# A change to a kernel

A Trainium2 kernel in Tile. Each change is traced through the code before it is run; then its result is given, and at the end why.

## The inputs

From the reference program:

~~~python
D_MODEL = 1024
BATCH = 1
SEQ = 256
DEPTH = 2
N_MIXERS = 2
N_CONV_LAYERS = (DEPTH + 1) // 2
N_ATTN_LAYERS = DEPTH // 2
N_HEADS = 16
HEAD_DIM = D_MODEL // N_HEADS
MOBA_BLOCK = 256
MOBA_TOP_K = 3
Q_CHUNK = 64
CONV_WIDTH = 31
D_FF = 4 * D_MODEL
N_MOD = 6
EPS = 1e-6
kernel_name = "hybrid_conv_moba_adaln_trunk"
_drawn_inputs = setup_inputs
def setup_inputs(seed: int = 0) -> dict:
    key = jax.random.key(seed)
    ks = iter(jax.random.split(key, 32))
    nrm = lambda shape, s: jax.random.normal(next(ks), shape, jnp.float32) * s
    D = D_MODEL
    return {
        "x": nrm((BATCH, SEQ, D), 1.0),
        "c": nrm((BATCH, D), 1.0),
        "ada_w": nrm((DEPTH, D, N_MOD * D), 0.5 * D ** -0.5),
        "ada_b": nrm((DEPTH, N_MOD * D), 0.02),
        "mix_norm_g": 1.0 + nrm((DEPTH, D), 0.1),
        "mlp_norm_g": 1.0 + nrm((DEPTH, D), 0.1),
        "conv_w_in": nrm((N_CONV_LAYERS, D, 2 * D), D ** -0.5),
        "conv_b_in": nrm((N_CONV_LAYERS, 2 * D), 0.02),
        "conv_dw": nrm((N_CONV_LAYERS, CONV_WIDTH, D), CONV_WIDTH ** -0.5),
        "conv_dw_b": nrm((N_CONV_LAYERS, D), 0.02),
        "conv_ln_g": 1.0 + nrm((N_CONV_LAYERS, D), 0.1),
        "conv_ln_b": nrm((N_CONV_LAYERS, D), 0.02),
        "conv_w_out": nrm((N_CONV_LAYERS, D, D), D ** -0.5),
        "conv_b_out": nrm((N_CONV_LAYERS, D), 0.02),
        "attn_w_qkv": nrm((N_ATTN_LAYERS, D, 3 * D), D ** -0.5),
        "attn_q_norm_g": 1.0 + nrm((N_ATTN_LAYERS, HEAD_DIM), 0.1),
        "attn_k_norm_g": 1.0 + nrm((N_ATTN_LAYERS, HEAD_DIM), 0.1),
        "attn_w_o": nrm((N_ATTN_LAYERS, D, D), D ** -0.5),
        "mlp_w1": nrm((DEPTH, D, D_FF), D ** -0.5),
        "mlp_w2": nrm((DEPTH, D_FF, D), D_FF ** -0.5),
    }
def setup_inputs(seed=0):
    import zlib
    import numpy as np
    out = dict(_drawn_inputs(seed))
    spreads = {}
    factors = {'conv_b_in': 8.0,
     'conv_dw_b': 7.632,
     'conv_ln_b': 8.0,
     'conv_b_out': 8.0,
     'attn_q_norm_g': 8.0,
     'attn_k_norm_g': 6.435}
    for name, (base, spread) in spreads.items():
        noise = np.random.default_rng([zlib.crc32(name.encode()), seed]).standard_normal(out[name].shape)
        drawn = base * np.exp(spread * noise) if base else spread * noise
        out[name] = __import__('jax').numpy.asarray(drawn.astype(out[name].dtype))
    for name, factor in factors.items():
        out[name] = (out[name] * factor).astype(out[name].dtype)
    return out
~~~

## The kernel

This version passes the check below. Lines that stand in the diff are not repeated here, as marked.

~~~python
from contextlib import ExitStack
import concourse.bass as bass
import concourse.tile as tile
from concourse import mybir
from concourse.masks import make_identity
from concourse._compat import with_exitstack
F32 = mybir.dt.float32
F32R = mybir.dt.float32r
I32 = mybir.dt.int32
AF = mybir.ActivationFunctionType
OP = mybir.AluOpType
AX = mybir.AxisListType
P = 128
S = 256
D = 1024
KT = D // P
FF = 4096
H = 16
DH = 64
TAPS = 31
# ... lines 21 to 27 stand in the diff
    nc = tc.nc
    sy, act, dve, pool, pe = nc.sync, nc.scalar, nc.vector, nc.gpsimd, nc.tensor
    const = ctx.enter_context(tc.tile_pool(name="const", bufs=1))
    wp = ctx.enter_context(tc.tile_pool(name="wp", bufs=3))
# ... lines 32 to 90 stand in the diff
    dve.memset(onesD, 1.0 / D)
    hsel = const.tile([P, 2], F32, name="hsel")
    dve.memset(hsel, 0.0)
    for h in range(2):
        dve.memset(hsel[h * DH:(h + 1) * DH, h:h + 1], 1.0 / DH)
    sel = const.tile([P, 32], F32, name="sel")
# ... lines 97 to 109 stand in the diff
    gm = const.tile([P, 2, 2, KT], F32, name="gm")
    def rsqrt(v, n):
        y = small.tile([P, 16], F32, name="rsq_y", tag="rsq_y")[:, :n]
        t = small.tile([P, 16], F32, name="rsq_t", tag="rsq_t")[:, :n]
        i = small.tile([P, 16], I32, name="rsq_i", tag="rsq_i")[:, :n]
        dve.tensor_scalar(i, v.bitcast(I32), 1, None, op0=OP.logical_shift_right)
        dve.tensor_scalar(y.bitcast(I32), i, -1.0, float(0x5F3759DF), op0=OP.mult, op1=OP.add)
        for _ in range(3):
            dve.tensor_mul(t, y, y)
# ... lines 119 to 246 stand in the diff
        wh, wl = split(r)
        for j in range(2):
            i = 2 * kp + j
            h = cp.tile([P, S], F32, name="h", bufs=3)
            dve.tensor_scalar(h, xnT[:, i, :], gm[:, 0, 0, i:i + 1], mod[:, 0, 0, i:i + 1], op0=OP.mult, op1=OP.add)
            act.copy(xh[:, i, :S], h)
# ... lines 253 to 267 stand in the diff
            for a in range(2):
                o = 256 * k + P * a
# ... lines 270 to 283 stand in the diff
    for n, i in enumerate(order):
        dve.tensor_sub(vT[:, i, :], vT[:, i, :], mps[:, :S])
        sq = cp.tile([P, S], F32, name="sq", bufs=3)
        act.activation(sq, vT[:, i, :], AF.Square)
        for t in range(2):
            pe.matmul(vps[:, t:t + 1], sq[:, t * P:(t + 1) * P], onesD[:, 0:1], start=(n == 0 and t == 0),
                      stop=(n == KT - 1), skip_group_check=True)
    vv = small.tile([P, 2], F32, name="vv")
    dve.tensor_scalar(vv, vps[:, :2], EPS, None, op0=OP.add)
    rl = rsqrt(vv, 2)
# ... lines 294 to 302 stand in the diff
    for i in range(KT):
        dve.tensor_mul(vT[:, i, :], vT[:, i, :], rps[:, :S])
        act.activation(vT[:, i, :], vT[:, i, :], AF.Silu, bias=V("ln_b", i), scale=V("ln_g", i))
        dve.tensor_copy(yh[:, i, :], vT[:, i, :])
        dve.tensor_sub(yl[:, i, :], vT[:, i, :], yh[:, i, :].bitcast(F32))
    def norm_prep(l, m, i, acc):
        if i == 0:
            act.activation(acc, xT[:, i, :], AF.Square)
        else:
            q = work.tile([P, S], F32, name="nsq")
            act.activation(q, xT[:, i, :], AF.Square)
            dve.tensor_add(acc, acc, q)
        g = gm[:, l, m, i:i + 1]
        act.activation(xh[:, i, :S], xT[:, i, :], AF.Copy, scale=g)
        dve.scalar_tensor_tensor(xl[:, i, :S], xT[:, i, :], g, xh[:, i, :S].bitcast(F32), op0=OP.mult, op1=OP.subtract)
    def norm_shift(l, v):
        sh = mod[:, l, v, :]
        act.copy(xh[:, :, S], sh)
        dve.tensor_sub(xl[:, :, S], sh, xh[:, :, S].bitcast(F32))
    def norm_scale(acc):
        ps = aux("nss")
        for t in range(2):
            pe.matmul(ps[:, t:t + 1], acc[:, t * P:(t + 1) * P], onesD[:, 0:1], start=True, stop=True)
        v = small.tile([P, 2], F32, name="nv")
        dve.tensor_scalar(v, ps[:, :2], EPS, None, op0=OP.add)
        r = rsqrt(v, 2)
        ps = aux("nrs")
# ... lines 330 to 366 stand in the diff
                    for k in range(KT):
# ... lines 368 to 397 stand in the diff
                                             op0=OP.mult, op1=OP.add)
                    if l == 0:
                        norm_prep(1, 0, n, acc)
                if l == 1:
                    po = aux("ot")
                    for j in range(2):
                        for t in range(2):
                            pe.transpose(po[:, t * 256 + j * P:t * 256 + (j + 1) * P],
                                         xT[:, 2 * b + j, t * P:(t + 1) * P], ident)
                    o = mp.tile([P, 512], F32, name="ot", bufs=2)
                    act.copy(o, po)
# ... lines 409 to 422 stand in the diff
        pool.iota(dist[:, 128:384], pattern=[[1, 256]], base=-128, channel_multiplier=-1,
                  allow_small_or_imprecise_dtypes=True)
# ... lines 425 to 492 stand in the diff
                        o = 256 * k + P * j
                        mm3(ps[:, :NE], wh[:, o:o + P], wl[:, o:o + P], xh[:, k, :], xl[:, k, :],
                            start=(k == 0), stop=(k == KT - 1))
# ... lines 496 to 505 stand in the diff
_OUTS = [((1, 256, 1024), "float32")]
def kernel(**inputs):
    import numpy as np
    import concourse.bacc as bacc
    from concourse.bass_utils import run_bass_kernel_spmd
    nc = bacc.Bacc("TRN2", target_bir_lowering=False, num_devices=1)
    arrays, args = {}, []
    for name in _INS:
        a = np.ascontiguousarray(inputs[name])
        arrays[f"in_{name}_dram"] = a
        args.append(nc.dram_tensor(f"in_{name}_dram", a.shape, mybir.dt.from_np(a.dtype), kind="ExternalInput").ap())
    for i, (shape, dtype) in enumerate(_OUTS):
        args.append(nc.dram_tensor(f"out_{i}_dram", shape, mybir.dt.from_np(np.dtype(dtype)), kind="ExternalOutput").ap())
    with tile.TileContext(nc) as tc:
        trunk(tc, *args)
    r = run_bass_kernel_spmd(nc, [arrays], core_ids=[0])
    return r.results[0]["out_0_dram"]
~~~

## The check

Each version is built for the chip and then run in the instruction-level simulator with its race detector on. The run must end, and the outputs must be finite and agree with the reference within bounds. A version can fail by a data race, a semaphore race, a deadlock, NaN or inf, wrong values, a read of memory that it has not written, or a refusal by the build. The simulator fills memory that was never written with NaN and refuses most reads of bytes that still belong to an earlier tile. Tile gives a tile its slot at its first write; tiles of one tag take their slots in the order in which the code first writes them, while other ready work may be reordered; a deadlock over slots is found when the kernel is built. The race detector takes semaphore waits and drains, with what follows from them, as order. Queue order serves between TensorE's matmuls and transposes, except in the row-tile case below; on another engine it does not order a compute instruction's write after an earlier compute instruction's read, whatever the distance. It also counts as data races, when nothing orders them, two engines on one PSUM bank and 32-partition quadrant, reads included; two matmuls from different row tiles of one tiling mode into one bank and quadrant; and two Pool instructions in which different Q7 cores both read or both write the same 16 partitions, the cores being counted from each operand's start partition. A wait on an engine's compute instruction covers its earlier compute instructions. Most reads of SBUF or PSUM bytes last written under another tensor's name are refused, padding included.

## Change 1, to the kernel above

~~~diff
--- before.py
+++ after.py
@@ -21,7 +21,7 @@
 EPS = 1e-6
 NE = S + 2
 POOL_KT = 3
-PE_CONV = (2, 3, 4, 5, 6, 7)
+PE_CONV = (3, 4, 5, 6, 7)
 @with_exitstack
 def trunk(ctx, tc, x, c, ada_w, ada_b, mix_g, mlp_g, w_in, b_in, dw, dw_b, ln_g, ln_b, w_out, b_out,
           w_qkv, qn_g, kn_g, w_o, w1, w2, out):
@@ -32,59 +32,56 @@
     work = ctx.enter_context(tc.tile_pool(name="work", bufs=3))
     small = ctx.enter_context(tc.tile_pool(name="small", bufs=4))
     mmp = ctx.enter_context(tc.tile_pool(name="mmp", bufs=4, space=bass.MemoryType.PSUM))
-    axp = ctx.enter_context(tc.tile_pool(name="axp", bufs=4, space=bass.MemoryType.PSUM))
+    axp = ctx.enter_context(tc.tile_pool(name="axp", bufs=3, space=bass.MemoryType.PSUM))
     dram = ctx.enter_context(tc.tile_pool(name="dram", bufs=2, space=bass.MemoryType.DRAM))
     def aux(name):
         return axp.tile([P, 512], F32, name=name, tag="ax")
+    def aux1(name):
+        return axp.tile([P, 512], F32, name=name, tag="a1", bufs=1)
     def mm_bank(name):
         return mmp.tile([P, 512], F32, name=name, tag="mm")
     cctx = ExitStack()
     cp = cctx.enter_context(tc.tile_pool(name="conv", bufs=1))
     sctx = ExitStack()
     sp = sctx.enter_context(tc.tile_pool(name="start", bufs=1))
-    xt = sp.tile([P, 2, D], F32, name="xt")
-    sy.dma_start(xt, x[0].rearrange("(t p) d -> p t d", p=P))
-    rows = const.tile([P, P], F32, name="rows")
-    VEC = {}
-    at = 0
-    def put(name, ap, n):
-        nonlocal at
-        act.dma_start(rows[at:at + n, :], ap)
-        VEC[name] = at
-        at += n
-    put("c", c[0].rearrange("(n p) -> n p", p=P), 8)
-    put("mix", mix_g.rearrange("l (n p) -> (l n) p", p=P), 16)
-    put("mlp", mlp_g.rearrange("l (n p) -> (l n) p", p=P), 16)
-    put("b_in", b_in[0].rearrange("(n p) -> n p", p=P), 16)
-    put("dw_b", dw_b[0].rearrange("(n p) -> n p", p=P), 8)
-    put("ln_g", ln_g[0].rearrange("(n p) -> n p", p=P), 8)
-    put("ln_b", ln_b[0].rearrange("(n p) -> n p", p=P), 8)
-    put("b_out", b_out[0].rearrange("(n p) -> n p", p=P), 8)
-    for nm, ap in (("qn", qn_g), ("kn", kn_g)):
-        VEC[nm] = at
-        for h in range(2):
-            act.dma_start(rows[at:at + 1, h * DH:(h + 1) * DH], ap)
-        at += 1
-    nrow = at
-    brow = const.tile([96, P], F32, name="brow")
-    act.dma_start(brow, ada_b.rearrange("l (n p) -> (l n) p", p=P))
     ident = const.tile([P, P], F32, name="ident")
     make_identity(nc, ident)
-    vec = const.tile([P, nrow], F32, name="vec")
-    pv = aux("pv")
-    pe.transpose(pv[:, :nrow], rows[:nrow, :], ident[:nrow, :nrow])
-    dve.tensor_copy(vec, pv[:, :nrow])
+    VEC, cols = {}, {}
+    def v128(ap):
+        return ap.rearrange("l (n p) -> (l n) p", p=P)
+    def stage(name, parts):
+        rows = sp.tile([P, P], F32, name=name + "r")
+        at = 0
+        for nm, ap, n in parts:
+            if ap.shape[-1] == P:
+                act.dma_start(rows[at:at + n, :], ap)
+            else:
+                for h in range(2):
+                    act.dma_start(rows[at:at + 1, h * DH:(h + 1) * DH], ap)
+            VEC[nm] = (name, at)
+            at += n
+        return rows[:at]
+    def stage_t(name, rows):
+        n = rows.shape[0]
+        ps = aux1("vt")
+        pe.transpose(ps[:, :n], rows, ident[:n, :n])
+        cols[name] = const.tile([P, n], F32, name=name)
+        dve.tensor_copy(cols[name], ps[:, :n])
     def V(name, i=0, n=1):
-        return vec[:, VEC[name] + i:VEC[name] + i + n]
+        t, at = VEC[name]
+        return cols[t][:, at + i:at + i + n]
+    rows_a = stage("va", [("c", v128(c), 8)])
+    warm = small.tile([P, 1], F32, name="warm")
+    dve.memset(warm, 0.0)
+    act.activation(warm, warm, AF.Sigmoid)
+    rows_b = stage("vb", [("mix", v128(mix_g), 16), ("adab", v128(ada_b), 96)])
     cond = const.tile([P, KT, 32], F32, name="cond")
     dve.memset(cond, 0.0)
+    stage_t("va", rows_a)
     csig = small.tile([P, KT], F32, name="csig")
     act.activation(csig, V("c", 0, KT), AF.Sigmoid)
     dve.tensor_mul(cond[:, :, 0], V("c", 0, KT), csig)
-    adab = const.tile([P, 96], F32, name="adab")
-    pb = aux("pb")
-    pe.transpose(pb[:, :96], brow, ident[:96, :96])
-    dve.tensor_copy(adab, pb[:, :96])
+    stage_t("vb", rows_b)
     ones1 = const.tile([P, 1], F32, name="ones1")
     dve.memset(ones1, 1.0)
     onesD = const.tile([P, P], F32, name="onesD")
@@ -97,13 +94,11 @@
     dve.tensor_add(sel, ident[:, 0:32], ident[:, 32:64])
     dve.tensor_add(sel, sel, ident[:, 64:96])
     dve.tensor_add(sel, sel, ident[:, 96:128])
-    gqk = const.tile([P, 1], F32, name="gqk")
-    dve.scalar_tensor_tensor(gqk, V("qn"), DH ** -0.5, V("kn"), op0=OP.mult, op1=OP.mult)
     xT = const.tile([P, KT, S], F32, name="xT")
     xh = const.tile([P, KT, NE], F32R, name="xh")
     xl = const.tile([P, KT, NE], F32R, name="xl")
-    pool.memset(xh.bitcast(F32), 0.0)
-    pool.memset(xl.bitcast(F32), 0.0)
+    pool.memset(xh[:, :, S:].bitcast(F32), 0.0)
+    pool.memset(xl[:, :, S:].bitcast(F32), 0.0)
     rs_ext = const.tile([P, NE], F32, name="rs_ext")
     dve.memset(rs_ext, 1.0)
     mod = const.tile([P, 2, 6, KT], F32, name="mod")
@@ -119,128 +114,145 @@
             dve.scalar_tensor_tensor(t, t, -0.5, v, op0=OP.mult, op1=OP.mult)
             dve.scalar_tensor_tensor(y, t, 1.5, y, op0=OP.add, op1=OP.mult)
         return y
+    def raw():
+        return wp.tile([P, 2048], F32, name="raw", bufs=5)
     def load(src):
-        r = wp.tile([P, 2048], F32, name="raw", bufs=5)
+        r = raw()
         sy.dma_start(r, src)
         return r
-    def split(r):
+    def split(r, pool_kt=POOL_KT):
         wh = wp.tile([P, 2048], F32R, name="wh")
         wl = wp.tile([P, 2048], F32R, name="wl")
         act.copy(wh, r)
-        m = 256 * (8 - POOL_KT)
+        m = 256 * (8 - pool_kt)
         dve.tensor_sub(wl[:, :m], r[:, :m], wh[:, :m].bitcast(F32))
         pool.tensor_tensor(wl[:, m:], r[:, m:], wh[:, m:].bitcast(F32), op=OP.subtract)
         return wh, wl
     def wview(w, a):
         return w.rearrange("p (a b) -> p a b", a=a)
+    def kmajor(src):
+        return src.rearrange("(k p) n -> p k n", p=P)
     def mm3(ps, wh, wl, ah, al, start, stop, **kw):
         pe.matmul(ps, wh, ah, start=start, stop=False, **kw)
         pe.matmul(ps, wh, al, start=False, stop=False, **kw)
         pe.matmul(ps, wl, ah, start=False, stop=stop, **kw)
-    def ada_cols(ps, l, col):
-        r = load(ada_w[l, :, col:col + 256].rearrange("(k p) n -> p k n", p=P))
-        rv = wview(r, KT)
-        for k in range(KT):
-            g = k % 4
-            pe.matmul(ps[32 * g:32 * g + 32, :], cond[:, k, :], rv[:, k, :], start=(k < 4), stop=(k >= 4),
-                      tile_position=(0, 32 * g), skip_group_check=True)
-    def ada_part(l, vs, i0):
-        ps = aux("ada")
-        for n, v in enumerate(vs):
-            ada_cols(ps[:, 256 * n:256 * n + 256], l, v * D + (i0 + (2 * n if len(set(vs)) == 1 else 0)) * P)
-        rs = work.tile([P, 512], F32, name="ada_s", bufs=2)
-        act.copy(rs, ps)
-        return rs
     def ada_finish(l, v, i0, rs):
         n = rs.shape[1] // P
-        ps = aux("adac")
+        ps = aux1("adac")
         for i in range(n):
             pe.matmul(ps[:, i:i + 1], rs[:, i * P:(i + 1) * P], ones1, start=True, stop=True)
         m = mod[:, l, v, i0:i0 + n]
-        dve.tensor_add(m, ps[:, :n], adab[:, 48 * l + 8 * v + i0:48 * l + 8 * v + i0 + n])
+        dve.tensor_add(m, ps[:, :n], V("adab", 48 * l + 8 * v + i0, n))
         if v in (1, 4):
             g = V("mix" if v == 1 else "mlp", 8 * l + i0, n)
             dve.scalar_tensor_tensor(gm[:, l, v // 4, i0:i0 + n], m, 1.0, g, op0=OP.add, op1=OP.mult)
-    def ada_half(l, v, half):
-        rs = ada_part(l, (v, v), 4 * half)
-        ada_finish(l, v, 4 * half, rs)
-    ssq = small.tile([P, 2], F32, name="ssq0")
-    junk = sp.tile([P, D], F32, name="junk")
-    for t in range(2):
-        act.activation(junk, xt[:, t], AF.Square, accum_out=ssq[:, t:t + 1])
-    v0 = small.tile([P, 2], F32, name="v0")
-    dve.tensor_scalar(v0, ssq, 1.0 / D, EPS, op0=OP.mult, op1=OP.add)
-    r0 = rsqrt(v0, 2)
-    xn = sp.tile([P, 2, D], F32, name="xn")
-    for t in range(2):
-        dve.tensor_scalar(xn[:, t], xt[:, t], r0[:, t:t + 1], None, op0=OP.mult)
+    def ada_pe(l, parts):
+        ps = aux("ada")
+        for n, (v, q) in enumerate(parts):
+            r = wview(load(kmajor(ada_w[l, :, v * D + q * 256:v * D + (q + 1) * 256])), KT)
+            for k in range(KT):
+                g = k % 4
+                pe.matmul(ps[32 * g:32 * g + 32, 256 * n:256 * n + 256], cond[:, k, :], r[:, k, :], start=(k < 4),
+                          stop=(k >= 4), tile_position=(0, 32 * g), skip_group_check=True)
+        rs = work.tile([P, 512], F32, name="ada_s", bufs=2)
+        act.copy(rs, ps)
+        for n, (v, q) in enumerate(parts):
+            ada_finish(l, v, 2 * q, rs[:, 256 * n:256 * n + 256])
+    dve_acc = {}
+    def ada_dve(l, v, q):
+        r = wview(load(kmajor(ada_w[l, :, v * D + q * 256:v * D + (q + 1) * 256])), KT)
+        if q % 2 == 0:
+            dve_acc[l, v] = work.tile([P, 512], F32, name="ada_a", bufs=2)
+        a = dve_acc[l, v][:, 256 * (q % 2):256 * (q % 2) + 256]
+        dve.tensor_scalar(a, r[:, 0, :], cond[:, 0, 0:1], None, op0=OP.mult)
+        for k in range(1, KT):
+            dve.scalar_tensor_tensor(a, r[:, k, :], cond[:, k, 0:1], a, op0=OP.mult, op1=OP.add)
+        if q % 2 == 1:
+            ada_finish(l, v, 2 * (q - 1), dve_acc[l, v])
     xnT = cp.tile([P, KT, S], F32, name="xnT")
-    for i in range(0, KT, 2):
-        for src, dst, cpy in ((xn, xnT, act.copy), (xt, xT, dve.tensor_copy)):
+    dq = cp.tile([P, KT, 32], F32, name="dq")
+    dwT = cp.tile([P, KT, TAPS], F32, name="dwT")
+    vT = cp.tile([P, KT, S], F32, name="vT")
+    def start_x():
+        xt = sp.tile([P, 2, D], F32, name="xt")
+        sy.dma_start(xt, x[0].rearrange("(t p) d -> p t d", p=P))
+        ssq = small.tile([P, 2], F32, name="ssq0")
+        junk = sp.tile([P, D], F32, name="junk")
+        for t in range(2):
+            act.activation(junk, xt[:, t], AF.Square, accum_out=ssq[:, t:t + 1])
+        v0 = small.tile([P, 2], F32, name="v0")
+        dve.tensor_scalar(v0, ssq, 1.0 / D, EPS, op0=OP.mult, op1=OP.add)
+        r0 = rsqrt(v0, 2)
+        for i in range(0, KT, 2):
             ps = aux("xtp")
             for j in range(2):
                 for t in range(2):
-                    pe.transpose(ps[:, j * S + t * P:j * S + (t + 1) * P],
-                                 src[:, t, (i + j) * P:(i + j + 1) * P], ident)
-            cpy(dst[:, i:i + 2, :].rearrange("p a b -> p (a b)"), ps)
-    Dr = sp.tile([32, KT, P], F32, name="Dr")
-    pool.memset(Dr, 0.0)
-    for g in range(4):
-        for j in range(4):
-            n = 8 if j < 3 else 7
-            pool.dma_start(Dr[8 * g:8 * g + n, :, 32 * j:32 * j + 32],
-                           dw[0, j:j + 4 * (n - 1) + 1:4, :].rearrange("q (i c) -> q i c", c=P)[:, :, 32 * g:32 * g + 32])
-    dwn = 8 - len(PE_CONV)
-    dwr = sp.tile([TAPS, D], F32, name="dwr")
-    pool.dma_start(dwr, dw[0])
-    dq = cp.tile([P, KT, 32], F32, name="dq")
-    ps = aux("dqp")
-    for i in range(KT):
-        pe.matmul(ps[:, 32 * i:32 * i + 32], Dr[:, i, :], ident[:32, :32], start=True, stop=True)
-    dve.tensor_copy(dq.rearrange("p a b -> p (a b)"), ps[:, :256])
-    dwT = cp.tile([P, KT, TAPS], F32, name="dwT")
-    ps = aux("dwp")
-    for i in range(KT):
-        pe.transpose(ps[:, TAPS * i:TAPS * (i + 1)], dwr[:, i * P:(i + 1) * P], ident[:TAPS, :TAPS])
-    dve.tensor_copy(dwT.rearrange("p a b -> p (a b)"), ps[:, :KT * TAPS])
-    vT = cp.tile([P, KT, S], F32, name="vT")
-    mean_ps = [None]
-    nconv = [0]
+                    pe.transpose(ps[:, j * S + t * P:j * S + (t + 1) * P], xt[:, t, (i + j) * P:(i + j + 1) * P], ident)
+            act.copy(xT[:, i:i + 2, :].rearrange("p a b -> p (a b)"), ps)
+        ps = aux("r0b")
+        for t in range(2):
+            pe.transpose(ps[:, t * P:(t + 1) * P], r0[:, t:t + 1].to_broadcast([P, P]), ident)
+        for i in range(KT):
+            dve.tensor_mul(xnT[:, i, :], xT[:, i, :], ps[:, :S])
+    def conv_consts():
+        Dr = sp.tile([32, KT, P], F32, name="Dr")
+        pool.memset(Dr, 0.0)
+        for g in range(4):
+            for j in range(4):
+                n = 8 if j < 3 else 7
+                src = dw[0, j:j + 4 * (n - 1) + 1:4, :].rearrange("q (i c) -> q i c", c=P)
+                pool.dma_start(Dr[8 * g:8 * g + n, :, 32 * j:32 * j + 32], src[:, :, 32 * g:32 * g + 32])
+        dwr = sp.tile([TAPS, D], F32, name="dwr")
+        pool.dma_start(dwr, dw[0])
+        ps = aux1("dqp")
+        for i in range(KT):
+            pe.matmul(ps[:, 32 * i:32 * i + 32], Dr[:, i, :], ident[:32, :32], start=True, stop=True)
+        dve.tensor_copy(dq.rearrange("p a b -> p (a b)"), ps[:, :256])
+        ps = aux1("dwp")
+        for i in range(KT):
+            pe.transpose(ps[:, TAPS * i:TAPS * (i + 1)], dwr[:, i * P:(i + 1) * P], ident[:TAPS, :TAPS])
+        dve.tensor_copy(dwT.rearrange("p a b -> p (a b)"), ps[:, :KT * TAPS])
+    UT = {}
     def conv_tile(i, psa, psg):
         sg = cp.tile([P, S], F32, name="sg", bufs=3)
         act.activation(sg, psg, AF.Sigmoid, bias=V("b_in", 8 + i))
-        u = cp.tile([P, 288], F32, name="u", bufs=3)
+        if i in PE_CONV:
+            u = cp.tile([P, 288], F32, name="u", bufs=3)
+        else:
+            u = cp.tile([P, 288], F32, name=f"u{i}")
         pool.memset(u[:, 0:TAPS - 1], 0.0)
         dve.scalar_tensor_tensor(u[:, TAPS - 1:TAPS - 1 + S], psa, V("b_in", i), sg, op0=OP.add, op1=OP.mult)
-        v = vT[:, i, :]
-        if i in PE_CONV:
-            du = dram.tile([P, 288], F32, name="du")
-            sy.dma_start(du[:, :286], u[:, :286])
-            G = cp.tile([P, 4, 284], F32, name="G", bufs=2)
-            for j in range(4):
-                w = 284 if j < 3 else 283
-                sy.dma_start(G[32 * j:32 * j + 32, :, :w], du.rearrange("(g c) x -> c g x", g=4)[:, :, j:j + w])
-            W = cp.tile([P, 4, 8, 32], F32, name="W", bufs=2)
-            pool.tensor_tensor(W, dq[:, i].rearrange("p (g q) -> p g q", g=4)[:, :, :, None].to_broadcast([P, 4, 8, 32]),
-                               sel[:, None, None, :].to_broadcast([P, 4, 8, 32]), op=OP.mult)
-            pool.memset(G[96:128, :, 283:284], 0.0)
-            ps = aux("cv")
-            for q in range(8):
-                for g in range(4):
-                    pe.matmul(ps[32 * g:32 * g + 32, :S], W[:, g, q, :], G[:, g, 4 * q:4 * q + S],
-                              start=(q == 0), stop=(q == 7), tile_position=(0, 32 * g))
-            act.activation(v, ps[:, :S], AF.Identity, bias=V("dw_b", i))
-        else:
-            dve.tensor_scalar(v, u[:, 0:S], dwT[:, i, 0:1], V("dw_b", i), op0=OP.mult, op1=OP.add)
-            for t in range(1, TAPS):
-                dve.scalar_tensor_tensor(v, u[:, t:t + S], dwT[:, i, t:t + 1], v, op0=OP.mult, op1=OP.add)
-    sctx.close()
+        if i not in PE_CONV:
+            UT[i] = u
+            return
+        du = dram.tile([P, 288], F32, name="du")
+        sy.dma_start(du[:, :286], u[:, :286])
+        G = cp.tile([P, 4, 284], F32, name="G", bufs=2)
+        pool.memset(G[96:128, :, 283:284], 0.0)
+        for j in range(4):
+            w = 284 if j < 3 else 283
+            sy.dma_start(G[32 * j:32 * j + 32, :, :w], du.rearrange("(g c) x -> c g x", g=4)[:, :, j:j + w])
+        W = cp.tile([P, 4, 8, 32], F32, name="W", bufs=2)
+        pool.tensor_tensor(W, dq[:, i].rearrange("p (g q) -> p g q", g=4)[:, :, :, None].to_broadcast([P, 4, 8, 32]),
+                           sel[:, None, None, :].to_broadcast([P, 4, 8, 32]), op=OP.mult)
+        ps = aux("cv")
+        for q in range(8):
+            for g in range(4):
+                pe.matmul(ps[32 * g:32 * g + 32, :S], W[:, g, q, :], G[:, g, 4 * q:4 * q + S],
+                          start=(q == 0), stop=(q == 7), tile_position=(0, 32 * g))
+        act.activation(vT[:, i, :], ps[:, :S], AF.Identity, bias=V("dw_b", i))
+    def conv_dve(i):
+        u, v = UT[i], vT[:, i, :]
+        dve.tensor_scalar(v, u[:, 0:S], dwT[:, i, 0:1], V("dw_b", i), op0=OP.mult, op1=OP.add)
+        for t in range(1, TAPS):
+            dve.scalar_tensor_tensor(v, u[:, t:t + S], dwT[:, i, t:t + 1], v, op0=OP.mult, op1=OP.add)
     banks = [mm_bank("ci") for _ in range(4)]
+    half = [b[:, j * S:(j + 1) * S] for b in banks for j in range(2)]
     for kp in range(4):
-        rs = ada_part(0, (1, 0), 2 * kp)
-        ada_finish(0, 1, 2 * kp, rs[:, 0:256])
-        ada_finish(0, 0, 2 * kp, rs[:, 256:512])
-        r = wp.tile([P, 2048], F32, name="raw", bufs=5)
+        ada_pe(0, ((1, kp), (0, kp)))
+        if kp == 0:
+            start_x()
+        r = raw()
         for j in range(2):
             sy.dma_start(r[:, 1024 * j:1024 * j + 1024].rearrange("p (a n) -> p a n", a=2),
                          w_in[0, (2 * kp + j) * P:(2 * kp + j + 1) * P, :].rearrange("p (a n) -> p a n", a=2)[:, :, :512])
@@ -253,15 +265,23 @@
             dve.tensor_sub(xl[:, i, :S], h, xh[:, i, :S].bitcast(F32))
             for n in range(8):
                 o = 1024 * j + n * P
-                mm3(banks[n // 2][:, (n % 2) * S:(n % 2 + 1) * S], wh[:, o:o + P], wl[:, o:o + P],
-                    xh[:, i, :S], xl[:, i, :S], start=(i == 0 and n % 2 == 0), stop=(i == KT - 1), skip_group_check=True)
+                mm3(half[n], wh[:, o:o + P], wl[:, o:o + P], xh[:, i, :S], xl[:, i, :S],
+                    start=(i == 0 and n % 2 == 0), stop=(i == KT - 1), skip_group_check=True)
+    conv_consts()
+    rows_c = stage("vc", [("b_in", v128(b_in), 16), ("dw_b", v128(dw_b), 8), ("ln_g", v128(ln_g), 8),
+                          ("ln_b", v128(ln_b), 8), ("b_out", v128(b_out), 8), ("mlp", v128(mlp_g), 16),
+                          ("qn", qn_g, 1), ("kn", kn_g, 1)])
+    stage_t("vc", rows_c)
+    sctx.close()
+    gqk = const.tile([P, 1], F32, name="gqk")
+    dve.scalar_tensor_tensor(gqk, V("qn"), DH ** -0.5, V("kn"), op0=OP.mult, op1=OP.mult)
     for i in range(4):
-        conv_tile(i, banks[i // 2][:, (i % 2) * S:(i % 2 + 1) * S], banks[2 + i // 2][:, (i % 2) * S:(i % 2 + 1) * S])
+        conv_tile(i, half[i], half[4 + i])
     for i in range(4, 8):
-        r = wp.tile([P, 2048], F32, name="raw", bufs=5)
+        r = raw()
         for a in range(2):
             sy.dma_start(r.rearrange("p (k a n) -> p k a n", k=KT, a=2)[:, :, a, :],
-                         w_in[0, :, a * D + i * P:a * D + (i + 1) * P].rearrange("(k p) n -> p k n", p=P))
+                         kmajor(w_in[0, :, a * D + i * P:a * D + (i + 1) * P]))
         wh, wl = split(r)
         ps = mm_bank("ci")
         for k in range(KT):
@@ -270,14 +290,17 @@
                 mm3(ps[:, a * S:(a + 1) * S], wh[:, o:o + P], wl[:, o:o + P], xh[:, k, :S], xl[:, k, :S],
                     start=(k == 0 and a == 0), stop=(k == KT - 1), skip_group_check=True)
         conv_tile(i, ps[:, 0:S], ps[:, S:2 * S])
-        if i >= 6:
-            ada_half(0, 2, i - 6)
+    for n in range(2):
+        ada_pe(0, ((2, 2 * n), (2, 2 * n + 1)))
     gb = const.tile([P, KT], F32, name="gb")
     dve.tensor_mul(gb, mod[:, 0, 2, :], V("b_out", 0, 8))
     for i in range(KT):
         dve.tensor_scalar(xT[:, i, :], xT[:, i, :], gb[:, i:i + 1], None, op0=OP.add)
+    for i in range(KT):
+        if i not in PE_CONV:
+            conv_dve(i)
+    order = list(PE_CONV) + [i for i in range(KT) if i not in PE_CONV]
     mps = aux("mean")
-    order = [i for i in range(KT)]
     for n, i in enumerate(order):
         pe.matmul(mps[:, :S], onesD, vT[:, i, :], start=(n == 0), stop=(n == KT - 1))
     vps = aux("var")
@@ -294,9 +317,6 @@
     rps = aux("rps")
     for t in range(2):
         pe.transpose(rps[:, t * P:(t + 1) * P], rl[:, t:t + 1].to_broadcast([P, P]), ident)
-    for v in (4, 3, 5):
-        for hf in range(2):
-            ada_half(0, v, hf)
     lp = cctx.enter_context(tc.tile_pool(name="lnout", bufs=1))
     yh = lp.tile([P, KT, S], F32R, name="yh")
     yl = lp.tile([P, KT, S], F32R, name="yl")
@@ -330,37 +350,40 @@
         for t in range(2):
             pe.transpose(ps[:, t * P:(t + 1) * P], r[:, t:t + 1].to_broadcast([P, P]), ident)
         dve.tensor_copy(rs_ext[:, :S], ps[:, :S])
-    def kouter(src, ah, al, gate, l, m):
+    def kouter(src, ah, al, gate, l, m, between=None):
         banks = [mm_bank("ko") for _ in range(4)]
+        o8 = [b[:, j * S:(j + 1) * S] for b in banks for j in range(2)]
         for kp in range(4):
-            r = load(src[2 * kp * P:(2 * kp + 2) * P, :].rearrange("(k p) n -> p k n", p=P))
-            wh, wl = split(r)
+            wh, wl = split(load(kmajor(src[2 * kp * P:(2 * kp + 2) * P, :])))
             for j in range(2):
                 i = 2 * kp + j
                 for n in range(8):
                     o = 1024 * j + n * P
-                    mm3(banks[n // 2][:, (n % 2) * S:(n % 2 + 1) * S], wh[:, o:o + P], wl[:, o:o + P],
-                        ah[:, i, :], al[:, i, :], start=(i == 0 and n % 2 == 0), stop=(i == KT - 1), skip_group_check=True)
+                    mm3(o8[n], wh[:, o:o + P], wl[:, o:o + P], ah[:, i, :], al[:, i, :],
+                        start=(i == 0 and n % 2 == 0), stop=(i == KT - 1), skip_group_check=True)
+        if between:
+            between()
         acc = work.tile([P, S], F32, name="acc", bufs=2)
         norm_shift(l, 3)
         for n in range(KT):
-            dve.scalar_tensor_tensor(xT[:, n, :], banks[n // 2][:, (n % 2) * S:(n % 2 + 1) * S],
-                                     gate[:, n:n + 1], xT[:, n, :], op0=OP.mult, op1=OP.add)
+            dve.scalar_tensor_tensor(xT[:, n, :], o8[n], gate[:, n:n + 1], xT[:, n, :], op0=OP.mult, op1=OP.add)
             norm_prep(l, m, n, acc)
         norm_scale(acc)
-    kouter(w_out[0], yh, yl, mod[:, 0, 2, :], 0, 1)
+    def ada_late():
+        for v in (4, 3):
+            for n in range(2):
+                ada_pe(0, ((v, 2 * n), (v, 2 * n + 1)))
+    kouter(w_out[0], yh, yl, mod[:, 0, 2, :], 0, 1, ada_late)
     cctx.close()
-    def scaled(ps, pl):
-        t = pl.tile([P, NE], F32, name="tx", bufs=4)
-        dve.tensor_mul(t, ps[:, :NE], rs_ext)
-        return t
-    def mlp(l, ada):
+    def mlp(l, slots):
+        def fill():
+            for f in slots.pop(0) if slots else ():
+                f()
         with tc.tile_pool(name=f"mlp{l}", bufs=1) as mp:
             sh = mp.tile([P, FF // P, S], F32R, name="sh")
             sl = mp.tile([P, FF // P, S], F32R, name="sl")
             for b in range(FF // 256):
-                r = load(w1[l, :, b * 256:(b + 1) * 256].rearrange("(k p) n -> p k n", p=P))
-                wh, wl = split(r)
+                wh, wl = split(load(kmajor(w1[l, :, b * 256:(b + 1) * 256])))
                 for j in range(2):
                     f = 2 * b + j
                     ps = mm_bank("m1")
@@ -368,30 +391,26 @@
                         o = 256 * k + P * j
                         mm3(ps[:, :NE], wh[:, o:o + P], wl[:, o:o + P], xh[:, k, :], xl[:, k, :],
                             start=(k == 0), stop=(k == KT - 1))
-                    t = scaled(ps, mp)
+                    t = mp.tile([P, NE], F32, name="tx", bufs=4)
+                    dve.tensor_mul(t, ps[:, :NE], rs_ext)
                     s = mp.tile([P, S], F32, name="s2", bufs=4)
                     act.activation(s, t[:, :S], AF.Relu, bias=t[:, S:S + 1])
                     act.activation(s, s, AF.Square)
                     dve.tensor_copy(sh[:, f, :], s)
                     dve.tensor_sub(sl[:, f, :], s, sh[:, f, :].bitcast(F32))
-                if ada:
-                    ada.pop(0)()
+                fill()
             acc = work.tile([P, S], F32, name="acc", bufs=2)
-            if l == 0:
-                norm_shift(1, 0)
             for b in range(D // 256):
                 ps = mm_bank("m2")
                 for kc in range(4):
-                    r = load(w2[l, kc * D:(kc + 1) * D, b * 256:(b + 1) * 256].rearrange("(k p) n -> p k n", p=P))
-                    wh, wl = split(r)
+                    wh, wl = split(load(kmajor(w2[l, kc * D:(kc + 1) * D, b * 256:(b + 1) * 256])))
                     for j in range(2):
                         for k in range(KT):
                             o = 256 * k + P * j
                             kk = kc * KT + k
                             mm3(ps[:, j * S:(j + 1) * S], wh[:, o:o + P], wl[:, o:o + P], sh[:, kk, :], sl[:, kk, :],
                                 start=(kk == 0 and j == 0), stop=(kk == FF // P - 1), skip_group_check=True)
-                    if ada and kc < 3:
-                        ada.pop(0)()
+                    fill()
                 for j in range(2):
                     n = 2 * b + j
                     dve.scalar_tensor_tensor(xT[:, n, :], ps[:, j * S:(j + 1) * S], mod[:, l, 5, n:n + 1], xT[:, n, :],
@@ -409,14 +428,14 @@
                     sy.dma_start(out[0, :, b * 256:(b + 1) * 256].rearrange("(t p) n -> p t n", p=P),
                                  o.rearrange("p (t n) -> p t n", t=2))
             if l == 0:
+                norm_shift(1, 0)
                 norm_scale(acc)
-            while ada:
-                ada.pop(0)()
-    later = []
-    for v in (1, 0, 2, 4, 3, 5):
-        for hf in range(2):
-            later.append(lambda v=v, hf=hf: ada_half(1, v, hf))
-    mlp(0, later)
+    seq = [(0, 5), (1, 1), (1, 0), (1, 2), (1, 4)]
+    seq = [lambda l=l, v=v, q=q: ada_dve(l, v, q) for l, v in seq for q in range(4)]
+    slots = [[] for _ in range(32)]
+    for n, f in enumerate(seq):
+        slots[n * 30 // len(seq)].append(f)
+    mlp(0, slots)
     with tc.tile_pool(name="attn", bufs=1) as ap:
         dist = ap.tile([P, 384], F32, name="dist")
         pool.iota(dist[:, 0:128], pattern=[[1, 128]], base=0, channel_multiplier=-1, allow_small_or_imprecise_dtypes=True)
@@ -425,68 +444,87 @@
         for a, w, base in ((0, 128, 0), (128, 256, 128)):
             pool.affine_select(dist[:, a:a + w], dist[:, a:a + w], pattern=[[-1, w]], base=base, channel_multiplier=1,
                                compare_op=OP.is_ge, fill=-1e30)
+        slopes = ap.tile([P, H], F32, name="slopes")
+        for h in range(H):
+            pool.memset(slopes[:, h:h + 1], 2.0 ** (-8.0 * (h + 1) / H))
         oh = ap.tile([P, KT, S], F32R, name="oh")
         ol = ap.tile([P, KT, S], F32R, name="ol")
-        def pair(i, t, tq, tk, tv):
-            q = ap.tile([P, S], F32, name="q", bufs=2)
-            k = ap.tile([P, S], F32, name="k", bufs=2)
-            v = ap.tile([P, S], F32, name="v", bufs=2)
+        qt = (slice(0, 128), slice(128, 384))
+        def heads4(b, tx):
+            q = [ap.tile([P, S], F32, name="q", bufs=4) for _ in range(2)]
+            k = [ap.tile([P, S], F32, name="k", bufs=4) for _ in range(2)]
+            v = [ap.tile([P, S], F32, name="v", bufs=4) for _ in range(2)]
             st = aux("st")
-            for m, (src, dst) in enumerate(((tq, q), (tk, k))):
-                dve.tensor_scalar(dst, src[:, :S], src[:, S:S + 1], None, op0=OP.add)
-                sq = ap.tile([P, S], F32, name="asq", bufs=3)
-                act.activation(sq, dst, AF.Square)
+            for z, dst in ((0, q), (1, k)):
+                for j in range(2):
+                    t = tx[z, j]
+                    sq = ap.tile([P, S], F32, name="asq", bufs=4)
+                    act.activation(sq, t[:, :S], AF.Square, bias=t[:, S:S + 1])
+                    for tt in range(2):
+                        o = 8 * z + 4 * j + 2 * tt
+                        pe.matmul(st[:, o:o + 2], sq[:, tt * P:(tt + 1) * P], hsel, start=True, stop=True)
+                    dve.tensor_scalar(dst[j], t[:, :S], t[:, S:S + 1], None, op0=OP.add)
+            vs = small.tile([P, 16], F32, name="vs")
+            dve.tensor_scalar(vs, st[:, :16], EPS, None, op0=OP.add)
+            r = rsqrt(vs, 16)
+            rb = ap.tile([P, 8, DH], F32, name="rb", bufs=2)
+            dve.tensor_copy(rb, r[:, 8:16, None].to_broadcast([P, 8, DH]))
+            kb = aux("kb")
+            for n in range(4):
+                pe.transpose(kb[:, n * P:(n + 1) * P], rb[:, 2 * n:2 * n + 2, :].rearrange("p a b -> p (a b)"), ident)
+            for j in range(2):
+                dve.scalar_tensor_tensor(k[j], k[j], gqk, kb[:, j * S:(j + 1) * S], op0=OP.mult, op1=OP.mult)
+            pvt = aux("pvt")
+            for j in range(2):
+                t = tx[2, j]
+                dve.tensor_scalar(v[j], t[:, :S], t[:, S:S + 1], None, op0=OP.add)
                 for tt in range(2):
-                    pe.matmul(st[:, 4 * m + 2 * tt:4 * m + 2 * tt + 2], sq[:, tt * P:(tt + 1) * P], hsel, start=True, stop=True)
-            vs = small.tile([P, 8], F32, name="vs")
-            dve.tensor_scalar(vs, st[:, :8], EPS, None, op0=OP.add)
-            r = rsqrt(vs, 8)
-            rb = ap.tile([P, 4, DH], F32, name="rb", bufs=2)
-            dve.tensor_copy(rb, r[:, 4:8, None].to_broadcast([P, 4, DH]))
-            kb = aux("kb")
-            for tt in range(2):
-                pe.transpose(kb[:, tt * P:(tt + 1) * P], rb[:, 2 * tt:2 * tt + 2, :].rearrange("p a b -> p (a b)"), ident)
-            dve.scalar_tensor_tensor(k, k, gqk, kb[:, :S], op0=OP.mult, op1=OP.mult)
-            dve.tensor_scalar(v, tv[:, :S], tv[:, S:S + 1], None, op0=OP.add)
-            pvt = aux("pvt")
-            for tt in range(2):
-                pe.transpose(pvt[:, tt * P:(tt + 1) * P], v[:, tt * P:(tt + 1) * P], ident)
-            vt = ap.tile([P, 2, P], F32, name="vt", bufs=2)
-            act.copy(vt.rearrange("p a b -> p (a b)"), pvt[:, :S])
-            po = aux("po")
-            for h in range(2):
-                hs = slice(h * DH, (h + 1) * DH)
-                slope = 2.0 ** (-8.0 * (2 * i + h + 1) / H)
-                bias = ap.tile([P, 384], F32, name="bias", bufs=2)
-                act.activation(bias, dist, AF.Copy, scale=slope)
-                ss = aux("ss")
-                pe.matmul(ss[:, 0:128], q[hs, 0:128], k[hs, 0:128], start=True, stop=False, skip_group_check=True)
-                pe.matmul(ss[:, 128:384], q[hs, 128:256], k[hs, 0:256], start=False, stop=True, skip_group_check=True)
-                p = ap.tile([P, 384], F32, name="p", bufs=2)
-                mx = small.tile([P, 2], F32, name="mx")
-                sm = small.tile([P, 2], F32, name="sm")
-                for tt, a, b in ((0, 0, 128), (1, 128, 384)):
-                    dve.scalar_tensor_tensor(p[:, a:b], ss[:, a:b], r[:, 2 * tt + h:2 * tt + h + 1], bias[:, a:b],
-                                             op0=OP.mult, op1=OP.add)
-                    dve.tensor_reduce(mx[:, tt:tt + 1], p[:, a:b], axis=AX.X, op=OP.max, negate=True)
-                    act.activation(p[:, a:b], p[:, a:b], AF.Exp, bias=mx[:, tt:tt + 1], accum_out=sm[:, tt:tt + 1])
-                dve.reciprocal(sm, sm)
-                for tt, a, b in ((0, 0, 128), (1, 128, 384)):
-                    dve.tensor_scalar(p[:, a:b], p[:, a:b], sm[:, tt:tt + 1], None, op0=OP.mult)
-                pt = aux("pt")
-                for n in range(3):
-                    pe.transpose(pt[:, n * P:(n + 1) * P], p[:, n * P:(n + 1) * P], ident)
-                pT = ap.tile([P, 384], F32, name="pT", bufs=2)
-                act.copy(pT, pt[:, :384])
-                pe.matmul(po[hs, 0:256], vt[:, 0, hs], pT[:, 0:256], start=True, stop=False, skip_group_check=True)
-                pe.matmul(po[hs, 128:256], vt[:, 1, hs], pT[:, 256:384], start=False, stop=True, skip_group_check=True)
-            act.copy(oh[:, i, :], po[:, :S])
-            dve.tensor_sub(ol[:, i, :], po[:, :S], oh[:, i, :].bitcast(F32))
+                    pe.transpose(pvt[:, (2 * j + tt) * P:(2 * j + tt + 1) * P], v[j][:, tt * P:(tt + 1) * P], ident)
+            vt = ap.tile([P, 4, P], F32, name="vt", bufs=2)
+            act.copy(vt.rearrange("p a b -> p (a b)"), pvt)
+            po = None
+            for j in range(2):
+                for h in range(2):
+                    hs = slice(h * DH, (h + 1) * DH)
+                    hd = 4 * b + 2 * j + h
+                    bias = ap.tile([P, 384], F32, name="bias", bufs=3)
+                    pool.tensor_tensor(bias, dist, slopes[:, hd:hd + 1].to_broadcast([P, 384]), op=OP.mult)
+                    ss = aux("ss")
+                    pe.matmul(ss[:, 0:128], q[j][hs, 0:128], k[j][hs, 0:128], start=True, stop=False,
+                              skip_group_check=True)
+                    pe.matmul(ss[:, 128:384], q[j][hs, 128:256], k[j][hs, 0:256], start=False, stop=True,
+                              skip_group_check=True)
+                    p = ap.tile([P, 384], F32, name="p", bufs=4)
+                    mx = small.tile([P, 2], F32, name="mx")
+                    sm = small.tile([P, 2], F32, name="sm")
+                    for tt in range(2):
+                        o = 4 * j + 2 * tt + h
+                        dve.scalar_tensor_tensor(p[:, qt[tt]], ss[:, qt[tt]], r[:, o:o + 1], bias[:, qt[tt]],
+                                                 op0=OP.mult, op1=OP.add)
+                        dve.tensor_reduce(mx[:, tt:tt + 1], p[:, qt[tt]], axis=AX.X, op=OP.max, negate=True)
+                        act.activation(p[:, qt[tt]], p[:, qt[tt]], AF.Exp, bias=mx[:, tt:tt + 1],
+                                       accum_out=sm[:, tt:tt + 1])
+                    dve.reciprocal(sm, sm)
+                    for tt in range(2):
+                        dve.tensor_scalar(p[:, qt[tt]], p[:, qt[tt]], sm[:, tt:tt + 1], None, op0=OP.mult)
+                    pt = aux("pt")
+                    for n in range(3):
+                        pe.transpose(pt[:, n * P:(n + 1) * P], p[:, n * P:(n + 1) * P], ident)
+                    pT = ap.tile([P, 384], F32, name="pT", bufs=3)
+                    act.copy(pT, pt[:, :384])
+                    if po is None:
+                        po = aux1("po")
+                    oc = po[hs, j * S:(j + 1) * S]
+                    pe.matmul(oc, vt[:, 2 * j, hs], pT[:, 0:256], start=(j == 0), stop=False, skip_group_check=True)
+                    pe.matmul(oc[:, 128:256], vt[:, 2 * j + 1, hs], pT[:, 256:384], start=False, stop=True,
+                              skip_group_check=True)
+                i = 2 * b + j
+                act.copy(oh[:, i, :], po[:, j * S:(j + 1) * S])
+                dve.tensor_sub(ol[:, i, :], po[:, j * S:(j + 1) * S], oh[:, i, :].bitcast(F32))
         for b in range(4):
             tx = {}
             for z in range(3):
-                r = load(w_qkv[0, :, z * D + b * 256:z * D + (b + 1) * 256].rearrange("(k p) n -> p k n", p=P))
-                wh, wl = split(r)
+                wh, wl = split(load(kmajor(w_qkv[0, :, z * D + b * 256:z * D + (b + 1) * 256])))
                 for j in range(2):
                     ps = mm_bank("qkv")
                     for k in range(KT):
@@ -496,10 +534,10 @@
                     t = ap.tile([P, NE], F32, name="tqkv", bufs=8)
                     dve.tensor_mul(t, ps[:, :NE], rs_ext)
                     tx[z, j] = t
-            for j in range(2):
-                pair(2 * b + j, None, tx[0, j], tx[1, j], tx[2, j])
+            heads4(b, tx)
+            ada_dve(1, 3, b)
         kouter(w_o[0], oh, ol, mod[:, 1, 2, :], 1, 1)
-    mlp(1, [])
+    mlp(1, [[lambda q=q: ada_dve(1, 5, q)] for q in range(4)])
 _INS = ["x", "c", "ada_w", "ada_b", "mix_norm_g", "mlp_norm_g", "conv_w_in", "conv_b_in", "conv_dw", "conv_dw_b",
         "conv_ln_g", "conv_ln_b", "conv_w_out", "conv_b_out", "attn_w_qkv", "attn_q_norm_g", "attn_k_norm_g",
         "attn_w_o", "mlp_w1", "mlp_w2"]
~~~

### Trace

**Step 1. The hunks, in order.**
- `PE_CONV` drops tile 2, so tiles 0, 1, 2 convolve on VectorE.
- `axp` goes to 3 buffers for tag "ax" and gains tag "a1" with one. `rows`, `brow`, `vec`, `adab` become staged tiles `va`, `vb`, `vc`.
- The `xh`/`xl` memsets shrink to columns 256 and 257.
- `split`, `raw`, `kmajor`, `ada_pe`, `ada_dve`, `start_x`, `conv_consts` and `conv_dve` are new or reshaped. `xn` goes away.
- The conv loop interleaves them; `order` is permuted; `kouter` gains `between`; `mlp` gains `slots`.
- Attention handles four heads per call, with `po` in "a1" and `slopes` on Pool.

**Step 2. PSUM space and slots.** `mmp` holds 4 banks, "ax" 3, "a1" 1, making 8 of 8. Can three "ax" banks deadlock? One chain of holds is `mps`, `vps`, `rps`. `mps` is last read by the `tensor_sub` loop, `vps` by `vv`, and neither waits on `rps`. In `heads4`, `st`, `kb`, `pvt`, then `ss`, `pt` per head each have a reader that needs no later "ax" tile. For "a1", `adac` is freed by `dve.tensor_add(m, ...)`; `po` is first written after the preceding `ada_dve`'s `adac`, and the next `adac` follows `heads4`. No cycle.

**Step 3. Staged vectors.** `va` has 8 rows, `vb` 16+96=112, `vc` 16+8+8+8+8+16+1+1=66. All are at most 128, and every row is filled over 128 columns: the `qn`/`kn` rows take two 64-wide DMAs. `stage_t` transposes `rows[:at]` with `ident[:n, :n]`. Is any `V` used too early? "c" follows `stage_t("va")`; "mix" and "adab" follow "vb" and serve `ada_pe(0, ((1, kp), (0, kp)))`; "b_in", "dw_b" and "qn" follow "vc". "mlp" is first needed at v=4, in `ada_late`, far later. Index `48 * l + 8 * v + i0` ends at 95, inside adab. All names have writers.

**Step 4. Narrower memset.** Who writes `xh[:, i, :256]` before a read? `act.copy(xh[:, i, :S], h)` does, with the matching `xl` subtract; the conv reads only `:S`. Columns 256:258 first matter in the MLP: column 256 comes from `norm_shift`, column 257 from the memset.

**Step 5. `start_x`.** `xT` is written by `act.copy` from transposes, four per bank. `r0b` transposes a broadcast of `r0`, so `ps[m, n]` is `r0` of token n, for t=0 and 1. `tensor_mul(xnT, xT, ps)` has one PSUM input. The call at kp=0 precedes the first `h`, and `xT` is altered by `gb` only afterwards, an edge Tile tracks.

**Step 6. Conv.** Tiles 0, 1, 2 keep their own tags `u0`..`u2`, so `UT` survives until `conv_dve`. Columns 0..29 are memset and 30..285 computed; tap 30 reads 30:286. For tile 3, `G[96:128, :, 283:284]` is memset and the j=3 DMA writes `:283`, disjoint; matmul q=7 reads 28:284, all written. Moving the memset before the DMAs makes it the first write; its slot needs the matmuls of the tile two earlier, whose `W` came from earlier Pool work. `order` is [3,4,5,6,7,0,1,2], with start on n=0 and stop on n=7. `vps` column 1 begins without start, on bits cleared by column 0, and overwrites, as the Trainium skill on PSUM has it.

**Step 7. adaLN on two paths.** `ada_pe`: the n=1 group's start clears the bank's bits after n=0 has finished, so nothing is lost. `ada_dve`: each partition sums `r[p,k,:]*cond[p,k]` over k=0..7, and `ones1` sums partitions. q=1 finishes i0=0 with four columns, q=3 finishes i0=4. `ada_a` has two buffers and one open at a time.

**Step 8. Timetable.** Slots are n*30//20 for n=0..19: 0, 1, 3, 4 for (0,5), through 28 for the last of (1,4). `fill` runs 16+16=32 times. (0,5) is done at slot 4, before the w2 loop. (1,1) sits at 6..10, before the first `norm_prep(1, 0, n, acc)` after slot 19. (1,0) ends at 16, before `norm_shift(1, 0)`. (1,2) and (1,4) precede attention's `kouter`; (1,3) is spread over b=0..3, before it. (1,5) fills the first four slots of `mlp(1)`. `ada_late` completes v=4 and v=3 before `norm_shift(l, 3)` and `norm_prep`. No modulation is read early.

**Step 9. Attention indices.** `st` column is 8z+4j+2tt+h. k statistics are 8..15, and pair n=2j+tt lands in `kb` columns j*256+tt*128, matching `kb[:, j * S:(j + 1) * S]`. q uses 4j+2tt+h. Head 4b+2j+h equals the old 2i+h with i=2b+j. `vt` index is 2j+tt. Values agree.

**Step 10. `po` shared by two pairs.** For j=0, h=0, start clears quadrants 0 and 1 over the whole 2 KiB bank; h=1 clears 2 and 3. For j=1, `start=(j == 0)` is False: columns 256:512 still have clear bits, so the first matmul overwrites, and the second adds on 384:512. No start at j=1 occurs. `act.copy` of the j=0 half shares the bank with j=1 matmuls; Tile orders that pair.

**Step 11. Pool work.** `slopes` memsets start at partition 0, in distinct columns; `bias` reads SBUF only, also from partition 0. Same Q7 cores, no PSUM operand.

**Step 12. SBUF bytes per partition, tiles padded to 32.** The MLP is tightest.
- wp: 40960+24576+24576=90112.
- const: 29344, from ident 512, va 32, vb 448, vc 288, cond 1024, ones1 32, onesD 512, hsel 32, sel 128, xT 8192, xh and xl 16512, rs_ext 1056, mod 384, gm 128, gqk 32, gb 32.
- work: nsq 3072, acc 2048, ada_s 4096, ada_a 4096 = 13312.
- small: 512*4=2048.
- mlp(1): 65536+4224+4096+4096=77952.

The sum is 212768 against about 208 KiB (224 less 16 KiB): hardly anything to spare. It fits on printed figures; a hidden builder allocation cannot be read here. The conv phase: 134816 plus cp 51808 plus sp 22016 is 208640; with `lp` in place of `sp`, 203008. Attention comes to about 198 KiB.

**Step 13. Weighing.** No fault was found. The riskiest access is the j=1 accumulation into `po` without a start, closed by `start=(j == 0)` clearing the whole bank in each quadrant pair. The residual risk is the thin margin in `mlp(1)`, which would show as a build refusal. The forecast is a pass.

Verdict before the run: it passes the check (chance of passing: 77 in 100).

### Result

The version passed the check.

## Why change 1 passed

A near version read memory that it had not written, or went out of bounds:

~~~text
RuntimeError: Attempt to read data for sbuf tensor mod_126 (id: 22) accessed memory that's partially uninitialized
~~~

From that version to this one:

~~~diff
--- before.py
+++ after.py
@@ -401,6 +401,4 @@
                 fill()
             acc = work.tile([P, S], F32, name="acc", bufs=2)
-            if l == 0:
-                norm_shift(1, 0)
             for b in range(D // 256):
                 ps = mm_bank("m2")
@@ -431,4 +429,5 @@
                                  o.rearrange("p (t n) -> p t n", t=2))
             if l == 0:
+                norm_shift(1, 0)
                 norm_scale(acc)
     seq = [(0, 5), (1, 1), (1, 0), (1, 2), (1, 4)]
~~~

The weakest place was the timing of `mod` against `norm_shift(1, 0)`, which reads all eight columns of `mod[:, 1, 0, :]`. `ada_dve` writes them only when `q` is odd: columns 0 to 3 at q=1, columns 4 to 7 at q=3. In `seq` the (1, 0) items are n=8 to 11, and `slots[n * 30 // len(seq)]` puts them at slots 12, 13, 15 and 16. The w1 loop calls `fill()` 16 times, using slots 0 to 15, so columns 4 to 7 are first written at slot 16, in the first trip of the w2 loop.

The near version called `norm_shift(1, 0)` before that loop, when only columns 0 to 3 existed. Its message names `mod_126` as "partially uninitialized", which fits; the reader is likely `act.copy(xh[:, :, S], sh)` or the subtract after it. This version calls it after the w2 loop, just before `norm_scale(acc)`, with every (1, 0) slot past.

In the kernel before the change the early call was safe, because `later` put both (1, 0) halves third and fourth, popped inside the w1 loop. The rule is from the code and the check: program order must write bytes before a read.

On a chip. No chip run of this version is shown, and a pass in the simulator leaves that open.

The trace in hindsight. The forecast was right. Step 8 decided it: "(1,0) ends at 16, before `norm_shift(1, 0)`" is exactly what separates the two versions. Step 13 named the `po` accumulation as the riskiest access instead; that closure also holds.

False: step 12, "Attention comes to about 198 KiB". The printed tiles give 66368 bytes in the attention pool, and 134816 + 66368 = 201184 bytes, or 196.5 KiB. The other sums recount, including 212768 for `mlp(1)`. The pass settles that doubt: the thin margin was enough for the build.

To carry over. When precomputation is spread over numbered slots in loops, compute the slot of the last write of each consumed range and compare it with the number of slots already run at the reader's place.
